# A change to a kernel

A Trainium2 kernel in raw Bass. Each change is traced through the code before it is run; then its result is given, and at the end why.

## The inputs

From the reference program:

~~~python
D_MODEL = 1024
BATCH = 1
SEQ = 512
DEPTH = 1
DEC_BATCH = 8
DEC_SEQ = 4
PAST_LEN = 4096
PAGE_SIZE = 128
HG_HEADS = 8
HG_DK = 128
HG_DV = 128
HG_WIDTH = HG_HEADS * HG_DK
HG_CHUNK = 64
SC_WIDTH = 1024
CONV_W = 3
N_GROUPS = 4
EXPERTS_PER_GROUP = 8
N_EXPERTS = N_GROUPS * EXPERTS_PER_GROUP
TOP_K = 2
D_EXPERT = 256
PLE_DIM = 256
EPS = 1e-6
IN_SIZES = (HG_WIDTH, HG_WIDTH, HG_WIDTH, HG_WIDTH, SC_WIDTH, SC_WIDTH, SC_WIDTH, D_MODEL, D_MODEL)
IN_COLS = 4 * HG_WIDTH + 3 * SC_WIDTH + 2 * D_MODEL
kernel_name = 'hgrn2_shortconv_hiermoe_ple_decode_step'
_drawn_inputs = setup_inputs
def setup_inputs(seed: int = 0) -> dict:
    key = jax.random.key(seed)
    ks = jax.random.split(key, 32)
    nrm = lambda k, shape, s=1.0: jax.random.normal(k, shape, jnp.float32) * s
    gain = lambda k, shape: 1.0 + 0.01 * jax.random.normal(k, shape, jnp.float32)
    return {
        'x_prompt': nrm(ks[0], (BATCH, SEQ, D_MODEL)),
        'x_sample': nrm(ks[1], (DEC_BATCH, DEC_SEQ, D_MODEL)),
        'state_hgrn': nrm(ks[2], (DEPTH, DEC_BATCH, HG_HEADS, HG_DK, HG_DV), 0.5),
        'state_conv': nrm(ks[3], (DEPTH, DEC_BATCH, CONV_W - 1, SC_WIDTH)),
        'p_prompt': nrm(ks[4], (DEPTH, BATCH, SEQ, PLE_DIM)),
        'p_sample': nrm(ks[5], (DEPTH, DEC_BATCH, DEC_SEQ, PLE_DIM)),
        'g_mix': gain(ks[6], (DEPTH, D_MODEL)),
        'w_in': nrm(ks[7], (DEPTH, D_MODEL, IN_COLS), D_MODEL ** -0.5),
        'hg_lower': nrm(ks[8], (DEPTH, HG_WIDTH)),
        'g_hg_out': gain(ks[9], (DEPTH, HG_WIDTH)),
        'w_br_a': nrm(ks[10], (DEPTH, HG_WIDTH, D_MODEL), HG_WIDTH ** -0.5),
        'w_conv': nrm(ks[11], (DEPTH, CONV_W, SC_WIDTH), CONV_W ** -0.5),
        'w_br_b': nrm(ks[12], (DEPTH, SC_WIDTH, D_MODEL), SC_WIDTH ** -0.5),
        'w_out': nrm(ks[13], (DEPTH, D_MODEL, D_MODEL), D_MODEL ** -0.5),
        'g_ffn': gain(ks[14], (DEPTH, D_MODEL)),
        'w_router_group': nrm(ks[15], (DEPTH, D_MODEL, N_GROUPS), D_MODEL ** -0.5),
        'b_router_group': nrm(ks[16], (DEPTH, N_GROUPS), 0.01),
        'w_router_expert': nrm(ks[17], (DEPTH, D_MODEL, N_EXPERTS), D_MODEL ** -0.5),
        'b_router_expert': nrm(ks[18], (DEPTH, N_EXPERTS), 0.01),
        'w_gate': nrm(ks[19], (DEPTH, N_EXPERTS, D_MODEL, D_EXPERT), D_MODEL ** -0.5),
        'w_up': nrm(ks[20], (DEPTH, N_EXPERTS, D_MODEL, D_EXPERT), D_MODEL ** -0.5),
        'w_down': nrm(ks[21], (DEPTH, N_EXPERTS, D_EXPERT, D_MODEL), D_EXPERT ** -0.5),
        'g_ple': gain(ks[22], (DEPTH, D_MODEL)),
        'w_ple_gate': nrm(ks[23], (DEPTH, D_MODEL, D_MODEL), D_MODEL ** -0.5),
        'w_ple_proj': nrm(ks[24], (DEPTH, PLE_DIM, D_MODEL), PLE_DIM ** -0.5),
        'g_final': gain(ks[25], (D_MODEL,)),
    }
def setup_inputs(seed=0):
    import zlib
    import numpy as np
    out = dict(_drawn_inputs(seed))
    spreads = {}
    factors = {'g_hg_out': 21.247,
     'b_router_expert': 9.715,
     'g_ple': 64.0,
     'g_final': 31.052,
     'g_ffn': 5.115,
     'b_router_group': 8.0}
    for name, (base, spread) in spreads.items():
        noise = np.random.default_rng([zlib.crc32(name.encode()), seed]).standard_normal(out[name].shape)
        drawn = base * np.exp(spread * noise) if base else spread * noise
        out[name] = __import__('jax').numpy.asarray(drawn.astype(out[name].dtype))
    for name, factor in factors.items():
        out[name] = (out[name] * factor).astype(out[name].dtype)
    return out
~~~

## The kernel

This version passes the check below. Parts that the changes do not touch are left out, as marked.

~~~python
from contextlib import ExitStack
import numpy as np
import concourse.bass as bass
from concourse import mybir
F32 = mybir.dt.float32
I32 = mybir.dt.int32
U32 = mybir.dt.uint32
U8 = mybir.dt.uint8
ALU = mybir.AluOpType
ACT = mybir.ActivationFunctionType
AX = mybir.AxisListType
P = 128
D = 1024
KT = D // P
TP = 512
NB, TB = 8, 4
TS = NB * TB
T = TP + TS
HF = T // 2
TOK = [128, 128, 128, 128, TS]
NT = len(TOK)
# ... lines 22 to 25 left out
NE, NG, EG = 32, 4, 8
DE = 256
PLE = 256
# ... lines 29 to 34 stand in the diff
MIX = [("hT", KT * T), ("X", GH * T), ("cum", GH * T), ("Q", GH * T), ("V", NT * 512), ("Kl", GH * T),
       ("Ql", GH * HF), ("A", GH * T), ("qc", GH * T), ("ktT", 5 * 512), ("U", GH * UW), ("C", KT * T),
       ("oT", KT * T), ("m", KT * T), ("S", GH * P), ("S0", 2 * NB * P), ("Vb", NB * P), ("tmp", 2 * T)]
# ... lines 38 to 81 left out
def layer(nc, a, o):
# ... lines 83 to 102 left out
    wo_chunk = len(chunks) - 2
# ... lines 104 to 129 left out
    with ExitStack() as ctx:
        def sb(name, shape, dt=F32):
            return ctx.enter_context(nc.sbuf_tensor(name, shape, dt))
        def sem(name):
            return ctx.enter_context(nc.semaphore(name))
        W = sb("weights", [P, 2, KT, 512])
        arena = sb("arena", [P, sum(s for _, s in MIX)])
        R, at = {}, 0
# ... lines 138 to 141 left out
        def area(off, size):
            return arena[:, off:off + size]
        hT = R["hT"].rearrange("p (k t) -> p k t", k=KT)
        X, cum, Q, A, qc, Kl = (R[k].rearrange("p (h t) -> p h t", h=GH) for k in ("X", "cum", "Q", "A", "qc", "Kl"))
        Ql = R["Ql"].rearrange("p (h t) -> p h t", h=GH)
        V = R["V"].rearrange("p (n d) -> p n d", n=NT)
# ... lines 148 to 153 left out
        S = R["S"].rearrange("p (c d) -> p c d", c=NC)
# ... lines 155 to 171 left out
        cst = sb("conv_hist", [P, KT, 16])
        ul = sb("conv_tail", [P, KT, 18])
# ... lines 174 to 178 left out
        tails = area(R["tmp@"], D)
        ew = [area(i * 6144, 6144) for i in range(2)]
        wgu = [e[:, 0:4096].rearrange("p (k n) -> p k n", k=KT) for e in ew]
        wdn = [e[:, 4096:6144].rearrange("p (k n) -> p k n", k=2) for e in ew]
        at = R["V@"] + NT * 512
        x1 = area(at, NT * D).rearrange("p (n d) -> p n d", n=NT)
        at += NT * D
        h2_at = at
        h2 = [area(at + i * D, D) for i in range(2)]
        h2T = area(at + 2 * D, D).rearrange("p (k t) -> p k t", k=KT)
# ... lines 189 to 194 stand in the diff
        squares = area(11 * D, D)
        assert 12 * D <= 2 * 6144
        at += 4 * D
        sg = [area(at + i * 256, 256) for i in range(2)]
        hid = [area(at + (2 + i) * 256, 256) for i in range(2)]
        hidT = [area(at + (4 + i) * 256, 256).rearrange("p (k t) -> p k t", k=2) for i in range(2)]
        at += 6 * 256
        yo = [area(at + i * D, D) for i in range(2)]
        at += 2 * D
        assert at <= R["oT@"]
        yk_at = [(4 + i) * D for i in range(7)] + [h2_at + i * D for i in range(3)]
        yk = [[area(yk_at[2 * t + k], D) for k in range(2)] for t in range(NT)]
        pt = area(R["C@"], NT * PLE).rearrange("p (n d) -> p n d", n=NT)
        pT = area(R["C@"] + NT * PLE, 2 * T).rearrange("p (k t) -> p k t", k=2)
        assert NT * PLE + 2 * T <= KT * T
        ppr = [area(R["oT@"] + t * D if t < 4 else R["m@"], D) for t in range(NT)]
        at = R["S@"]
        wpp = area(at, 2 * D).rearrange("p (k n) -> p k n", k=2)
# ... lines 213 to 220 left out
        tb = area(at, NE * 4).bitcast(I32).rearrange("p (e c) -> p e c", e=NE)
        at += NE * 4
        assert at <= R["tmp@"] + 2 * T
        at = R["hT@"] + 2 * 6144
# ... lines 225 to 229 left out
        oh = area(at + 136, 2 * NE).rearrange("p (k e) -> p k e", k=2)
        junk = area(at + 200, NE)
# ... lines 232 to 236 left out
        ftab = area(at + 414, 4).bitcast(I32)
        flag = area(at + 418, 1)[0:1].bitcast(I32)
# ... lines 239 to 245 stand in the diff
        tab_dram = nc.dram_tensor("route_table", [NE * RANKS, 4], I32).ap()
        tile_ready = [sem(f"tile_ready{p}") for p in range(2)]
# ... lines 248 to 267 left out
        pp_copied, gf_loaded = sem("ple_proj_copied"), sem("g_final_loaded")
        ple_w = sem("ple_gate_loaded")
# ... lines 270 to 289 left out
        def rsqrt(v, link, x, y, u):
            link(v.tensor_scalar(y.bitcast(I32), x.bitcast(I32), -0.5, float(0x5F3759DF), ALU.mult, ALU.add))
            for _ in range(3):
                link(v.tensor_tensor(u, y, y, ALU.mult))
                link(v.tensor_tensor(u, u, x, ALU.mult))
                link(v.tensor_scalar(u, u, -0.5, 1.5, ALU.mult, ALU.add))
                link(v.tensor_tensor(y, y, u, ALU.mult))
        def rstd(v, link, sums, r):
            link(v.tensor_scalar(sums, sums, 1.0 / D, EPS, ALU.mult, ALU.add))
# ... lines 299 to 303 left out
        def tok(t):
            return slice(t * P, t * P + TOK[t])
# ... lines 306 to 310 left out
        def lvq(l):
            hs = 64 >> l
# ... lines 313 to 322 stand in the diff
            @block.sync
            def _(sp):
                sp.dma_start(ident[:, :], a["c_ident"]).then_inc(id_loaded, 16)
                for t in range(NT):
                    src = a["x_prompt"][0, t * P:t * P + P, :] if t < 4 else a["x_sample"].rearrange("b t d -> (b t) d")
                    sp.dma_start(xt[0:TOK[t], t, :], src).then_inc(x_loaded[t], 16)
# ... lines 329 to 333 left out
                def load_chunk():
# ... lines 335 to 339 left out
                    sp.dma_start(W[:, c % 2], chunks[c][2].rearrange("(k p) n -> p k n", p=P)).then_inc(w_loaded[c % 2], 16)
# ... lines 341 to 348 left out
                for i, (kind, x) in enumerate(ev):
                    if n_chunk[0] < len(chunks) and first_use.get(n_chunk[0] - 1, len(ev)) == i:
                        load_chunk()
                    if (kind, x) == ("ga", 0):
# ... lines 353 to 357 left out
                        sp.dma_start(wpp, a["w_ple_proj"][0].rearrange("(k p) n -> p k n", p=P)).then_inc(p_loaded, 16)
                        for t in range(NT):
                            src = a["x_prompt"][0, t * P:t * P + P, :] if t < 4 else a["x_sample"].rearrange("b t d -> (b t) d")
                            sp.dma_start(x1[0:TOK[t], t, :], src).then_inc(x1_loaded, 16)
# ... lines 362 to 405 left out
            def _(act):
                step, d2a_n = Count(), Count()
                def link(ins):
                    ins.then_inc(act_step, 1)
                    act.wait_ge(act_step, step.next())
# ... lines 411 to 413 left out
                for kind, x in ev:
                    if kind == "xT":
                        n = TOK[x]
                        act.wait_ge(x_loaded[x], 16)
                        nc.scalar.activation(R["X"][0:n, 0:D], xt[0:n, x, :], ACT.Square, accum_out=ss[0:n, x:x + 1]).then_inc(a2d, 1)
                        act.wait_ge(a2d, x + 1)
                    elif kind == "fg":
# ... lines 421 to 425 left out
                        nc.scalar.activation(split(X[:, x % 4, :]), halves(b), ACT.Copy).then_inc(freed, 1)
                    elif kind in ("q", "og"):
                        b, freed = waits_tile(act, kind, x)
                        from_dve()
                        nc.scalar.activation(split(tmp[:, x % 2, :]), halves(b), ACT.Tanh, scale=0.5).then_inc(a2d, 1)
                    elif kind == "v":
                        b, freed = waits_tile(act, kind, x)
                        g, t = x
# ... lines 434 to 440 stand in the diff
                        nc.scalar.activation(Kl, qc, ACT.Ln, bias=eps[:, 1:2]).then_inc(a2d, 1)
                        from_dve()
# ... lines 443 to 450 left out
                    elif kind == "kT":
                        for h in range(GH):
                            b, freed = full(act, ("kT", x, h))
                            nc.scalar.activation(ktT[:, h], ps[:, b, :].rearrange("p (c d) -> p c d", c=NC),
                                                 ACT.Copy).then_inc(freed, 1)
                        b, freed = full(act, ("kTs", x))
                        nc.scalar.activation(ktTs[0:TS], ps[0:TS, b, :].rearrange("p (h d) -> p h d", h=GH),
                                             ACT.Copy).then_inc(freed, 1)
# ... lines 459 to 467 left out
                    elif kind == "stB":
                        b, freed = full(act, ("o", x))
                        nc.scalar.activation(oT[:, x, 0:TP], ps[:, b, :], ACT.Copy).then_inc(freed, 1)
                        b, freed = full(act, ("os", x))
                        nc.scalar.activation(oT[:, x, TP:T], ps[:, b, 0:TS], ACT.Copy).then_inc(freed, 1)
                    elif kind == "cc":
                        b, freed = waits_tile(act, kind, x)
                        nc.scalar.activation(split(C[:, x, :]), halves(b), ACT.Copy).then_inc(freed, 1)
                    elif kind == "ch":
# ... lines 477 to 479 left out
                        nc.scalar.activation(u[:, 2:2 + TP], C[:, x, 0:TP], ACT.Copy).then_inc(a2d, 1)
                        us = u[:, 2 + TP:UW].rearrange("p (b t) -> p b t", b=NB)
                        nc.scalar.activation(us[:, :, 2:2 + TB], C[:, x, TP:T].rearrange("p (b t) -> p b t", b=NB),
                                             ACT.Copy).then_inc(a2d, 1)
                        nc.scalar.activation(us[:, :, 0:2], cst[:, x, :].rearrange("p (b t) -> p b t", b=NB),
                                             ACT.Copy).then_inc(a2d, 1)
                        nc.scalar.activation(ul[:, x, 0:2], C[:, x, TP - 2:TP], ACT.Copy).then_inc(a2d, 1)
                        nc.scalar.activation(ul[:, x, 2:18].rearrange("p (b t) -> p b t", b=NB),
                                             C[:, x, TP:T].rearrange("p (b t) -> p b t", b=NB)[:, :, 2:4],
                                             ACT.Copy).then_inc(a2d, 1)
                    elif kind == "stat":
                        if x % 2:
                            from_dve()
                            for j in (x - 1, x):
                                b, freed = waits_tile(act, kind, j)
                                nc.scalar.activation(split(tmp[:, j % 2, :]), halves(b), ACT.Ln, bias=eps[:, 0:1],
                                                     scale=1.0 / P).then_inc(freed, 1)
                    elif kind == "norm":
                        for j in (x - 1, x):
                            after_tile(act, "stat", j)
                            nc.scalar.activation(tmp[:, j % 2, :], tmp[:, j % 2, :], ACT.Exp, scale=-0.5).then_inc(a2d, 1)
                    elif kind in ("gb", "ga"):
                        b, freed = waits_tile(act, kind, x)
                        from_dve()
                        nc.scalar.activation(split(SG[:, x % 4, :]), halves(b), ACT.Tanh, scale=0.5).then_inc(freed, 1)
                    elif kind == "pT":
                        act.wait_ge(pt_ready, x + 1)
                        nc.scalar.activation(pT[:, :, tok(x)], ps[:, 4 + x % 4, 0:2 * P].rearrange("p (k t) -> p k t", k=2)[:, :, 0:TOK[x]],
                                             ACT.Copy).then_inc(pt_copied, 1)
            @block.vector
            def _(dve):
                v = nc.vector
                step, a2d_n = Count(), Count()
                def link(ins):
                    ins.then_inc(dve_step, 1)
                    dve.wait_ge(dve_step, step.next())
# ... lines 516 to 531 left out
                for kind, x in ev:
                    if kind == "xT":
# ... lines 534 to 542 left out
                        if x == 0:
# ... lines 544 to 546 left out
                            v.tensor_copy(cst[:, :, :], ps[:, 5, 0:128].rearrange("p (k c) -> p k c", k=KT)).then_inc(rows_freed, 1)
# ... lines 548 to 552 left out
                    elif kind == "gates":
# ... lines 554 to 561 left out
                        v.scalar_tensor_tensor(R["qc"], R["X"], -1.0, R["X"], ALU.mult, ALU.min).then_inc(d2a, 1)
# ... lines 563 to 566 left out
                        for h in range(GH):
                            for c in range(NC):
                                s = slice(c * P, c * P + P)
                                v.tensor_tensor_scan(cum[:, h, s], ones[:, :], qc[:, h, s], 0.0, ALU.mult,
                                                     ALU.add).then_inc(dve_step, 1)
                                step.next()
                            v.tensor_tensor_scan(cum[:, h, TP:T], keep[:, :], qc[:, h, TP:T], 0.0, ALU.mult,
                                                 ALU.add).then_inc(dve_step, 1)
# ... lines 575 to 671 left out
                    elif kind == "stB":
# ... lines 673 to 676 left out
                        for i in range(2):
                            b, freed = full(dve, ("si", x, i))
                            y = S0[:, s, 4 * i:4 * i + 4, :]
                            v.tensor_tensor(y, y, ps[:, b, :].rearrange("p (b d) -> p b d", b=4), ALU.add).then_inc(freed, 1)
# ... lines 681 to 736 left out
                    elif kind == "ya":
                        b, freed = waits_tile(dve, kind, x)
                        link(v.tensor_tensor(split(SG[:, x % 4, :]), split(SG[:, x % 4, :]), halves(b), ALU.mult))
                        v.tensor_tensor(m[:, x, :], m[:, x, :], SG[:, x % 4, :], ALU.add).then_inc(freed, 1)
                        after_tile(dve, kind, x)
            @block.tensor
            def _(pe):
                mm, tr = nc.tensor.matmul, nc.tensor.transpose
# ... lines 745 to 760 left out
                for kind, x in ev:
# ... lines 762 to 773 left out
                    elif kind in COL and kind != "v" or kind in ("yb", "ya"):
# ... lines 775 to 777 left out
                        if (kind, x) == ("yb", 0):
                            for j in range(KT):
                                after_tile(pe, "cb", j)
                        if (kind, x) == ("ya", 0):
                            for j in range(KT):
# ... lines 783 to 785 left out
                        src = {"yb": C, "ya": oT}.get(kind, hT)
                        col = (x % 4) * P
                        for k in range(KT):
                            for s in range(2):
                                ins = mm(ps[:, b + s, 0:HF], W[:, c % 2, k, col:col + P], src[:, k, s * HF:s * HF + HF],
                                         start=(k == 0), stop=(k == KT - 1))
                        ins.then_inc(tile_ready[n % 2], 1)
                    elif kind == "v":
                        g, t = x
# ... lines 795 to 802 stand in the diff
                        if x:
                            pe.wait_ge(tails_ready, 1)
# ... lines 805 to 813 left out
                    elif kind == "sc":
                        pe.wait_ge(lev_ready, 2 * (LEV * x[0] + x[1] + 1))
                        hs = 64 >> x[1]
                        for h in range(GH):
                            b = empty(("sc", x, h))
                            for c in range(NC):
                                ins = mm(ps[:, b, 64 * c:64 * c + 64], Kl[:, h, c * P:c * P + P], Ql[:, h, 64 * c:64 * c + 64],
# ... lines 821 to 894 left out
        x1_ready, r_ready, h2_ready = sem("x1_ready"), sem("rstd_ready"), sem("h2_ready")
        h2_out = [sem(f"h2_out{i}") for i in range(2)]
        wo_ready, h2t_ready, h2t_copied, lg_ready = sem("wo_ready"), sem("h2t_ready"), sem("h2t_copied"), sem("logits_ready")
# ... lines 898 to 903 left out
        def load_expert(sp, e, s):
            gate = a["w_gate"][0][bass.ds(e, 1)].rearrange("e (k p) n -> p (e k) n", p=P)
            up = a["w_up"][0][bass.ds(e, 1)].rearrange("e (k p) n -> p (e k) n", p=P)
            sp.dma_start(wgu[s][:, :, 0:DE], gate).then_inc(gu_loaded[s], 16)
            sp.dma_start(wgu[s][:, :, DE:2 * DE], up).then_inc(gu_loaded[s], 16)
        def load_down(sp, e, s):
            down = a["w_down"][0][bass.ds(e, 1)].rearrange("e (k p) n -> p (e k) n", p=P)
            sp.dma_start(wdn[s][:, :, :], down).then_inc(dn_loaded[s], 16)
        with nc.Block() as block:
            @block.sync
            def _(sp):
                for s in range(2):
                    load_expert(sp, s, s)
# ... lines 917 to 924 stand in the diff
                sp.wait_ge(rec_out, 16 * 2 * NT)
                sp.dma_start(tb[0:CAP], tab_dram.rearrange("(e r) c -> r e c", r=RANKS)[0:CAP]).then_inc(tab_in, 16)
# ... lines 927 to 932 left out
            def _(pool):
# ... lines 934 to 938 left out
                for t in range(NT):
                    pool.wait_ge(rec_ready, t + 1)
                    for k in range(2):
                        n = TOK[t]
# ... lines 943 to 947 left out
            def _(pe):
                mm, tr = nc.tensor.matmul, nc.tensor.transpose
                c0, c1 = wo_chunk, wo_chunk + 1
                def project(t, cols):
                    n, b = TOK[t], 2 * (t % 2)
                    if t >= 2:
# ... lines 954 to 960 stand in the diff
                    n = TOK[t]
                    pe.wait_ge(h2_ready, t + 1)
                    if t:
                        pe.wait_ge(h2t_copied, t)
                    else:
                        pe.wait_ge(pp_copied, 2)
                    for k in range(KT):
                        ins = tr(ps[:, 4 + k // 4, (k % 4) * P:(k % 4) * P + n], h2[t % 2][0:n, k * P:k * P + P], ident[0:n, 0:n])
                    ins.then_inc(h2t_ready, 1)
# ... lines 970 to 974 left out
                    for k in range(KT):
                        ins = mm(ps[0:n, 6, 0:36], h2T[:, k, 0:n], wr[:, k, :], start=(k == 0), stop=(k == KT - 1))
                    ins.then_inc(lg_ready, 1)
                def rank(t):
                    n = TOK[t]
                    pe.wait_ge(m_ready, t + 1)
                    for u in range(t):
                        mm(ps[0:n, 7, 0:NE], ones[:, 0:n], M[:, u, :], start=(u == 0), stop=False)
                    mm(ps[0:n, 7, 0:NE], tri[0:n, 0:n], M[0:n, t, :], start=(t == 0), stop=True).then_inc(rank_ready, 1)
                for s, c in enumerate((c0, c1)):
                    pe.wait_ge(w_loaded[c % 2], 16 * (c // 2 + 1))
                    for t in range(2):
                        project(t, (s,))
# ... lines 988 to 1001 stand in the diff
                        rank(t)
                    if t + 1 < NT:
                        route(t + 1)
                for u in range(NT):
                    ins = mm(ps[:, 5, 0:NE], ones[0:TOK[u], :], M[0:TOK[u], u, :], start=(u == 0), stop=(u == NT - 1))
                ins.then_inc(rank_ready, 1)
                pe.wait_ge(pp_copied, 3)
                ple_proj(pe, 4, 2)
            @block.scalar
            def _(act):
                step = Count()
                def link(ins):
                    ins.then_inc(step2["act"], 1)
                    act.wait_ge(step2["act"], step.next())
                def norm(t):
                    n = TOK[t]
                    act.wait_ge(x1_ready, t + 1)
                    if t >= 2:
                        act.wait_ge(h2_out[t % 2], 16 * (t // 2))
                        act.wait_ge(h2t_ready, t - 1)
                    nc.scalar.activation(h2[t % 2][0:n, :], x1[0:n, t, :], ACT.Square, accum_out=ss[0:n, t:t + 1]).then_inc(r_ready, 1)
                def turned(t):
                    n = TOK[t]
                    act.wait_ge(h2t_ready, t + 1)
                    if t:
                        act.wait_ge(lg_ready, t)
                    nc.scalar.activation(h2T[:, :, 0:n], ps[:, 4:6, :].rearrange("p s (k t) -> p (s k) t", k=4)[:, :, 0:n],
# ... lines 1029 to 1036 stand in the diff
                norm(1)
                turned(0)
                for t in range(NT):
                    n = TOK[t]
# ... lines 1041 to 1052 left out
            def _(dve):
                v = nc.vector
                step = Count()
                def link(ins):
                    ins.then_inc(step2["dve"], 1)
                    dve.wait_ge(step2["dve"], step.next())
# ... lines 1059 to 1061 left out
                for k in range(2):
                    link(v.tensor_copy(rec[:, :, k, 0], tokno))
                    link(v.tensor_scalar(rec[:, :, k, 1], tokno, float(k * T), None, ALU.add))
                link(v.memset(g8, -3.0e38))
                def residual(t):
# ... lines 1067 to 1073 stand in the diff
                    rstd(v, link, ss[0:n, t:t + 1], rs[0:n, t:t + 1])
                    v.scalar_tensor_tensor(h2[t % 2][0:n, :], x1[0:n, t, :], rs[0:n, t:t + 1], gffn[0:n, :], ALU.mult,
                                           ALU.mult).then_inc(h2_ready, 1)
                def choose(t):
                    n = TOK[t]
                    dve.wait_ge(lg_ready, t + 1)
                    L = lg[0:n, :]
                    link(v.tensor_tensor(L, ps[0:n, 6, 0:36], rb[0:n, :], ALU.add))
# ... lines 1082 to 1089 left out
                    link(v.tensor_reduce(sel[0:n, :], own[0:n].rearrange("p g e -> p e g"), AX.X, ALU.add))
# ... lines 1091 to 1098 left out
                    v.tensor_tensor(M[0:n, t, :], oh[0:n, 0, :], oh[0:n, 1, :], ALU.add).then_inc(m_ready, 1)
                def place(t):
# ... lines 1101 to 1107 left out
                    link(v.tensor_reduce(rf[0:n, 13:15], before[0:n], AX.X, ALU.add))
                    link(v.scalar_tensor_tensor(slot[0:n, t, :], rf[0:n, 7:9], float(RANKS), rf[0:n, 13:15], ALU.mult, ALU.add))
# ... lines 1110 to 1121 left out
                link(v.tensor_reduce(rf[:, 15:16], ps[:, 5, 0:NE], AX.X, ALU.max))
                link(v.tensor_scalar(flag, rf[0:1, 15:16], float(CAP), None, ALU.is_gt))
        gathered = [sem(f"gathered{i}") for i in range(2)]
# ... lines 1125 to 1130 stand in the diff
        vstep = sem("expert_dve_step")
        with nc.Block() as block:
            @block.sync
            def _(sp):
                sp.wait_ge(gu_ready, 1)
                load_expert(sp, 2, 0)
                with sp.Fori(0, NE // 2 - 2) as i:
# ... lines 1138 to 1143 left out
                sp.wait_ge(gu_ready, NE - 2)
                load_expert(sp, NE - 1, 1)
                for e in (NE - 3, NE - 2):
# ... lines 1147 to 1150 left out
            def _(pool):
                zero, bound = pool.to_reg(0), pool.alloc_register("bound")
                def gather(e, s, first=False):
                    if not first:
                        pool.wait_ge(t_ready, e - 1)
                    nc.gpsimd.tensor_copy(gidx[s][0:CAP], tb[0:CAP, bass.ds(e, 1), 0]).then_inc(g_idx, 1)
# ... lines 1157 to 1161 left out
                def scatter(e, s):
                    pool.wait_ge(yo_a, e + 1)
                    pool.wait_ge(yo_v, e + 1)
                    nc.gpsimd.tensor_copy(sidx[s][0:CAP], tb[0:CAP, bass.ds(e, 1), 1]).then_inc(s_idx, 1)
# ... lines 1166 to 1180 left out
                for s in range(2):
                    pool.wait_ge(y_out[s], 16 * (NE // 2))
# ... lines 1183 to 1185 left out
            def phases(eng, prologue, body):
# ... lines 1187 to 1192 left out
                body(NE - 2, 0, True, False)
                body(NE - 1, 1, False, False)
            @block.tensor
            def _(pe):
                mm, tr = nc.tensor.matmul, nc.tensor.transpose
                def turn(e, s, n):
# ... lines 1199 to 1201 left out
                    for k in range(KT):
                        r = CAP if k else P
                        ins = tr(ps[:, k // 4, (k % 4) * P:(k % 4) * P + r], xg[s][0:r, k * P:k * P + P], ident[0:r, 0:r])
                    ins.then_inc(t_ready, 1)
                def gate_up(e, s, n):
                    pe.wait_ge(gu_loaded[s], n)
                    pe.wait_ge(t_cp_a, e + 1)
# ... lines 1209 to 1215 stand in the diff
                    i16 = lambda add: 16 * (half + add) if half is not None else 8 * (e - s) + 16 * add
                    pe.wait_ge(hid_ready, e + 1)
                    for k in range(2):
                        r = CAP if k else P
# ... lines 1220 to 1226 left out
                    pe.wait_ge(dn_loaded[s], i16(1))
                    pe.wait_ge(ht_copied, e + 1)
                    wait_for(pe, yo_a, e)
# ... lines 1230 to 1236 stand in the diff
                    turn(0, 0, 16)
                    turn(1, 1, 16)
                    gate_up(0, 0, 32)
                phases(pe, prologue, body)
            @block.scalar
            def _(act):
                def copy_t(e, s):
                    act.wait_ge(t_ready, e + 1)
                    wait_for(act, gu_ready, e - 1)
                    nc.scalar.activation(xgT[s][:, 0:4, 0:CAP], ps[:, 0, :].rearrange("p (k t) -> p k t", k=4)[:, :, 0:CAP],
                                         ACT.Copy).then_inc(t_cp_a, 1)
                def gate(e, s):
# ... lines 1249 to 1254 stand in the diff
                    nc.scalar.activation(yo[s][0:CAP, 0:512], ps[0:CAP, 4, :], ACT.Copy).then_inc(yo_a, 1)
                def body(e, s, more, more2):
                    if more:
# ... lines 1258 to 1267 left out
            def _(dve):
                v = nc.vector
                def copy_t(e, s):
                    dve.wait_ge(t_ready, e + 1)
                    wait_for(dve, gu_ready, e - 1)
                    v.tensor_copy(xgT[s][:, 4:8, 0:CAP], ps[:, 1, :].rearrange("p (k t) -> p k t", k=4)[:, :, 0:CAP]).then_inc(t_cp_v, 1)
                def gate(e, s):
                    dve.wait_ge(tanh_done, e + 1)
                    v.tensor_scalar(sg[s][0:CAP], sg[s][0:CAP], 0.5, 0.5, ALU.mult, ALU.add).then_inc(vstep, 1)
# ... lines 1277 to 1289 stand in the diff
                    v.tensor_copy(hidT[s][:, :, 0:CAP], ps[:, 6, 0:DE].rearrange("p (k t) -> p k t", k=2)[:, :, 0:CAP]).then_inc(ht_copied, 1)
                    if more:
# ... lines 1292 to 1302 left out
        f_t, f_tc, f_gu, f_tanh, f_hid, f_ht, f_hc, f_dn, f_yo, f_v = (sem("more_" + n) for n in (
            "transposed", "copied", "gate_up", "tanh", "hid", "hidT", "hidT_copied", "down", "rows", "dve_step"))
        BLOCKS = (T - CAP + P - 1) // P
        with nc.If(over > 0):
            with nc.Block() as block:
                @block.sync
                def _(sp):
                    def blocks(e):
                        for b in range(BLOCKS):
                            if not (isinstance(e, int) and b == 0):
                                sp.wait_ge(f_y, 16 * BLOCKS * e + 16 * b)
                            if b == 0:
                                one = bass.ds(e, 1)
                                sp.dma_start(wgu[0][:, :, 0:DE], a["w_gate"][0][one].rearrange("e (k p) n -> p (e k) n", p=P)).then_inc(f_w, 16)
                                sp.dma_start(wgu[0][:, :, DE:2 * DE], a["w_up"][0][one].rearrange("e (k p) n -> p (e k) n", p=P)).then_inc(f_w, 16)
                                sp.dma_start(wdn[0], a["w_down"][0][one].rearrange("e (k p) n -> p (e k) n", p=P)).then_inc(f_w, 16)
                                sp.wait_ge(f_w, 48 * e + 48)
                            sp.dma_start(ftab, tab_dram[bass.ds(RANKS * e + P * b + CAP, P), :]).then_inc(f_tab, 16)
# ... lines 1321 to 1323 left out
                    sp.wait_ge(f_y, 16 * BLOCKS * NE)
# ... lines 1325 to 1339 left out
                def _(pe):
                    mm, tr = nc.tensor.matmul, nc.tensor.transpose
# ... lines 1342 to 1361 left out
                def _(act):
                    with act.Fori(0, NE * BLOCKS) as j:
                        act.wait_ge(f_gu, j + 1)
                        nc.scalar.activation(sg[0], ps[:, 2, 0:DE], ACT.Tanh, scale=0.5).then_inc(f_tanh, 1)
                @block.vector
                def _(dve):
                    v = nc.vector
                    with dve.Fori(0, NE * BLOCKS) as j:
                        dve.wait_ge(f_t, j + 1)
                        v.tensor_copy(xgT[0], ps[:, 0:2, :].rearrange("p s (k t) -> p (s k) t", k=4)).then_inc(f_tc, 1)
                        dve.wait_ge(f_tanh, j + 1)
                        v.tensor_scalar(sg[0], sg[0], 0.5, 0.5, ALU.mult, ALU.add).then_inc(f_v, 1)
                        dve.wait_ge(f_v, 2 * j + 1)
                        v.tensor_tensor(sg[0], sg[0], ps[:, 2, 0:DE], ALU.mult).then_inc(f_v, 1)
# ... lines 1376 to 1379 left out
                        v.tensor_copy(hidT[0], ps[:, 6, 0:DE].rearrange("p (k t) -> p k t", k=2)).then_inc(f_hc, 1)
                        dve.wait_ge(f_dn, j + 1)
                        v.tensor_copy(yo[0].rearrange("p (s d) -> p s d", s=2), ps[:, 4:6, :]).then_inc(f_yo, 1)
# ... lines 1383 to 1385 left out
        pg_ready, tanh3, x3_ready, r4_ready, out_ready = (sem(n) for n in (
# ... lines 1387 to 1389 left out
        with nc.Block() as block:
            @block.sync
            def _(sp):
                for t in range(NT):
                    for k in range(2):
                        r0 = k * T + t * P
                        sp.dma_start(yk[t][k][0:TOK[t], :], y_dram[r0:r0 + TOK[t], :]).then_inc(y_in[t], 16)
# ... lines 1397 to 1404 left out
            def _(pe):
                mm, tr = nc.tensor.matmul, nc.tensor.transpose
                def turn(t):
                    n = TOK[t]
# ... lines 1409 to 1411 left out
                    for k in range(KT):
# ... lines 1413 to 1415 left out
                for t in range(NT):
                    n, b = TOK[t], 2 + 2 * (t % 2)
                    if t >= 2:
                        pe.wait_ge(x3_ready, t - 1)
# ... lines 1420 to 1426 stand in the diff
                    if t + 2 < NT:
                        turn(t + 2)
            @block.scalar
            def _(act):
                def rms(t, done):
                    n = TOK[t]
# ... lines 1433 to 1439 left out
                for t in range(NT):
                    n, b = TOK[t], 2 + 2 * (t % 2)
                    if t + 2 < NT:
                        norm2(t + 2)
# ... lines 1444 to 1451 stand in the diff
            def _(dve):
                v = nc.vector
                step = Count()
                def link(ins):
                    ins.then_inc(step3["dve"], 1)
                    dve.wait_ge(step3["dve"], step.next())
                def experts_in(t):
                    n, x = TOK[t], x1[0:TOK[t], t, :]
                    dve.wait_ge(y_in[t], 32)
                    link(v.tensor_tensor(x, x, yk[t][0][0:n, :], ALU.add))
                    v.tensor_tensor(x, x, yk[t][1][0:n, :], ALU.add).then_inc(x2_ready, 1)
# ... lines 1463 to 1467 left out
                def turned(t):
                    n = TOK[t]
# ... lines 1470 to 1472 left out
                    v.tensor_tensor(h3T[t % 2][:, :, 0:n], ps[:, 0:2, :].rearrange("p s (k t) -> p (s k) t", k=4)[:, :, 0:n],
# ... lines 1474 to 1477 left out
                turned(1)
                for t in range(NT):
# ... lines 1480 to 1486 stand in the diff
                    if t + 2 < NT:
                        turned(t + 2)
# ... lines 1489 to 1520 left out
    arrays, ins, outs = {}, {}, {}
# ... lines 1522 to 1532 left out
~~~

## The check

Each version is built for the chip and then run in the instruction-level simulator with its race detector on. The run must end, and the outputs must be finite and agree with the reference within bounds. A version can fail by a data race, a semaphore race, a deadlock, NaN or inf, wrong values, a read of memory that it has not written, or a refusal by the build. The simulator fills memory that was never written with NaN and refuses most reads of bytes that still belong to an earlier tile.

## Change 1, to the kernel above

~~~diff
--- before.py
+++ after.py
@@ -29,6 +29,7 @@
 EPS = 1e-6
 CAP = 64
 RANKS = 640
+UP = 64
 FAR = 1 << 20
 UW = 2 + TP + NB * (TB + 2)
 COL = dict(q=0, fg=1024, v=2048, og=3072, cb=4096, cc=5120, ch=6144, ga=7168, gb=8192)
@@ -189,6 +190,7 @@
         at += 3 * D
         xg = [area(at + i * D, D) for i in range(2)]
         xgT = [area(at + (2 + i) * D, D).rearrange("p (k t) -> p k t", k=KT) for i in range(2)]
+        moved = area(at + 2 * D, 512)
         h3 = [area(at + i * D, D) for i in range(2)]
         h3T = [area(at + (2 + i) * D, D).rearrange("p (k t) -> p k t", k=KT) for i in range(2)]
         s3, out3 = [area(i * D, D) for i in range(2)], [area((2 + i) * D, D) for i in range(2)]
@@ -239,7 +241,8 @@
         expj = area(at + 420, 4)
         own = area(at + 424, NG * EG).rearrange("p (g e) -> p g e", g=NG)
         before = area(at + 456, 2 * NE).rearrange("p (k e) -> p k e", k=2)
-        assert at + 456 + 2 * NE <= R["V@"] + NT * 512
+        up = [area(at + 456 + 2 * NE + i * DE, DE) for i in range(2)]
+        assert at + 456 + 2 * NE + 2 * DE <= R["V@"] + NT * 512
         ps = ctx.enter_context(nc.psum_tensor("ps", [P, 8, 512], F32))
         h2_dram = nc.dram_tensor("h2_rows", [T, D], F32).ap()
         y_dram = nc.dram_tensor("expert_rows", [2 * T, D], F32).ap()
@@ -313,10 +316,13 @@
             if hs <= 2:
                 return Ql.rearrange("p h (b i) -> p (h b) i", i=hs)
             return Ql[:, :, 0:256].rearrange("p h (b i) -> p h b i", i=hs)
+        def at_half(t, c):
+            u = UP * c if TOK[t] <= UP else 0
+            return slice(u, u + TOK[t])
         def ple_proj(pe, t, b):
             for k in range(2):
                 for c in range(2):
-                    ins = nc.tensor.matmul(ps[0:TOK[t], b + c, :], pT[:, k, tok(t)], wpp[:, k, 512 * c:512 * c + 512],
+                    ins = nc.tensor.matmul(ps[at_half(t, c), b + c, :], pT[:, k, tok(t)], wpp[:, k, 512 * c:512 * c + 512],
                                            start=(k == 0), stop=(k == 1))
             ins.then_inc(pp_ready, 1)
         with nc.Block() as block:
@@ -434,7 +440,11 @@
                         if g:
                             for bank in (("o", 3), ("os", 3), ("si", 3, 0), ("si", 3, 1)):
                                 full(act, bank)
-                        nc.scalar.activation(V[0:TOK[t], t, :], ps[0:TOK[t], b, :], ACT.Copy).then_inc(freed, 1)
+                        if TOK[t] <= UP:
+                            link(nc.scalar.activation(V[0:TOK[t], t, 0:256], ps[0:TOK[t], b, 0:256], ACT.Copy))
+                            nc.scalar.activation(V[0:TOK[t], t, 256:512], ps[UP:UP + TOK[t], b, 0:256], ACT.Copy).then_inc(freed, 1)
+                        else:
+                            nc.scalar.activation(V[0:TOK[t], t, :], ps[0:TOK[t], b, :], ACT.Copy).then_inc(freed, 1)
                     elif kind == "gates":
                         from_dve()
                         link(nc.scalar.activation(qc, qc, ACT.Exp))
@@ -795,8 +805,13 @@
                         c = chunk_of[kind, x]
                         pe.wait_ge(w_loaded[c % 2], 16 * (c // 2 + 1))
                         for k in range(KT):
-                            ins = mm(ps[0:TOK[t], b, :], hT[:, k, tok(t)], W[:, c % 2, k, :], start=(k == 0),
-                                     stop=(k == KT - 1))
+                            if TOK[t] <= UP:
+                                for u in range(2):
+                                    ins = mm(ps[u * UP:u * UP + TOK[t], b, 0:256], hT[:, k, tok(t)],
+                                             W[:, c % 2, k, 256 * u:256 * u + 256], start=(k == 0), stop=(k == KT - 1))
+                            else:
+                                ins = mm(ps[0:TOK[t], b, :], hT[:, k, tok(t)], W[:, c % 2, k, :], start=(k == 0),
+                                         stop=(k == KT - 1))
                         ins.then_inc(tile_ready[n % 2], 1)
                     elif kind == "kT":
                         pe.wait_ge(kt_ready, x + 1)
@@ -917,8 +932,9 @@
                     load_down(sp, s, s)
                 sp.dma_start(gfin, a["g_final"].unsqueeze(0).to_broadcast([P, D])).then_inc(gf_loaded, 16)
                 for t in range(NT):
+                    if t == NT - 1:
+                        sp.wait_ge(wo_ready, NT)
                     for c in range(2) if t == NT - 1 else ():
-                        sp.wait_ge(*((h2t_ready, NT - 1), (wo_ready, NT))[c])
                         sp.dma_start(W[:, (wo_chunk + c) % 2], a["w_ple_gate"][0][:, 512 * c:512 * c + 512].rearrange("(k p) n -> p k n", p=P)).then_inc(ple_w, 16)
                     sp.wait_ge(h2_ready, t + 1)
                     sp.dma_start(h2_dram[tok(t), :], h2[t % 2][0:TOK[t], :]).then_inc(h2_out[t % 2], 16)
@@ -954,7 +970,7 @@
                         pe.wait_ge(x1_ready, t - 1)
                     for k in range(KT):
                         for s in cols:
-                            ins = mm(ps[0:n, b + s, :], m[:, k, tok(t)], W[:, (c0 + s) % 2, k, :], start=(k == 0), stop=(k == KT - 1))
+                            ins = mm(ps[at_half(t, s), b + s, :], m[:, k, tok(t)], W[:, (c0 + s) % 2, k, :], start=(k == 0), stop=(k == KT - 1))
                     if 1 in cols:
                         ins.then_inc(wo_ready, 1)
                 def route(t):
@@ -988,14 +1004,14 @@
                 route(0)
                 for t in range(NT):
                     if 0 < t < NT - 1:
-                        project(t + 1, (1,))
+                        project(t + 1, (1,) if t + 1 < NT - 1 else (0, 1))
                         rank(t)
-                    if t + 2 < NT:
+                    if t + 2 < NT - 1:
                         project(t + 2, (0,))
-                    elif t == 3:
+                    if t == 3:
                         pe.wait_ge(x1_ready, 4)
                         ple_proj(pe, 2, 2)
-                    else:
+                    if t == 4:
                         pe.wait_ge(x1_ready, 5)
                         ple_proj(pe, 3, 0)
                     if t in (0, NT - 1):
@@ -1029,8 +1045,11 @@
                                          ACT.Copy).then_inc(h2t_copied, 1)
                 def keep_ple(t, b):
                     act.wait_ge(pp_ready, t + 1)
-                    nc.scalar.activation(ppr[t][0:TOK[t], :].rearrange("p (s d) -> p s d", s=2), ps[0:TOK[t], b:b + 2, :],
-                                         ACT.Copy).then_inc(pp_copied, 1)
+                    for c in range(2):
+                        ins = nc.scalar.activation(ppr[t][0:TOK[t], 512 * c:512 * c + 512], ps[at_half(t, c), b + c, :], ACT.Copy)
+                        if c == 0:
+                            link(ins)
+                    ins.then_inc(pp_copied, 1)
                 keep_ple(0, 4)
                 keep_ple(1, 6)
                 norm(0)
@@ -1067,7 +1086,12 @@
                     n, b = TOK[t], 2 * (t % 2)
                     dve.wait_ge(wo_ready, t + 1)
                     y = x1[0:n, t, :].rearrange("p (s d) -> p s d", s=2)
-                    v.tensor_tensor(y, y, ps[0:n, b:b + 2, :], ALU.add).then_inc(x1_ready, 1)
+                    if n <= UP:
+                        link(v.tensor_copy(moved[0:n], ps[at_half(t, 1), b + 1, :]))
+                        link(v.tensor_tensor(y[:, 0], y[:, 0], ps[0:n, b, :], ALU.add))
+                        v.tensor_tensor(y[:, 1], y[:, 1], moved[0:n], ALU.add).then_inc(x1_ready, 1)
+                    else:
+                        v.tensor_tensor(y, y, ps[0:n, b:b + 2, :], ALU.add).then_inc(x1_ready, 1)
                 def scaled(t):
                     n = TOK[t]
                     dve.wait_ge(r_ready, t + 1)
@@ -1125,6 +1149,7 @@
         g_idx, s_idx = sem("gather_index"), sem("scatter_index")
         t_ready, t_cp_a, t_cp_v = sem("xg_transposed"), sem("xgT_copied_act"), sem("xgT_copied_dve")
         gu_ready, tanh_done, hid_ready = sem("gate_up_ready"), sem("tanh_done"), sem("hid_ready")
+        up_copied = sem("up_copied")
         ht_ready, ht_copied, dn_ready = sem("hidT_ready"), sem("hidT_copied"), sem("down_ready")
         yo_a, yo_v = sem("rows_copied_act"), sem("rows_copied_dve")
         y_out = [sem(f"expert_rows_out{i}") for i in range(2)]
@@ -1209,7 +1234,9 @@
                     pe.wait_ge(t_cp_v, e + 1)
                     wait_for(pe, hid_ready, e - 1)
                     for k in range(KT):
-                        ins = mm(ps[0:CAP, 2 + s, :], xgT[s][:, k, 0:CAP], wgu[s][:, k, :], start=(k == 0), stop=(k == KT - 1))
+                        for u in range(2):
+                            ins = mm(ps[u * UP:u * UP + CAP, 2 + s, 0:DE], xgT[s][:, k, 0:CAP], wgu[s][:, k, u * DE:u * DE + DE],
+                                     start=(k == 0), stop=(k == KT - 1))
                     ins.then_inc(gu_ready, 1)
                 def body(e, s, more, more2):
                     half = (e - s) // 2 if isinstance(e, int) else None
@@ -1230,7 +1257,7 @@
                     wait_for(pe, yo_v, e)
                     for k in range(2):
                         for c in range(2):
-                            ins = mm(ps[0:CAP, 4 + c, :], hidT[s][:, k, 0:CAP], wdn[s][:, k, 512 * c:512 * c + 512], start=(k == 0),
+                            ins = mm(ps[c * UP:c * UP + CAP, 4 + c, :], hidT[s][:, k, 0:CAP], wdn[s][:, k, 512 * c:512 * c + 512], start=(k == 0),
                                      stop=(k == 1))
                     ins.then_inc(dn_ready, 1)
                 def prologue():
@@ -1249,6 +1276,7 @@
                     act.wait_ge(gu_ready, e + 1)
                     wait_for(act, hid_ready, e - 1)
                     nc.scalar.activation(sg[s][0:CAP], ps[0:CAP, 2 + s, 0:DE], ACT.Tanh, scale=0.5).then_inc(tanh_done, 1)
+                    nc.scalar.activation(up[s][0:CAP], ps[UP:UP + CAP, 2 + s, 0:DE], ACT.Copy).then_inc(up_copied, 1)
                 def rows_out(e, s, n):
                     act.wait_ge(dn_ready, e + 1)
                     wait_for(act, y_out[s], n)
@@ -1277,13 +1305,14 @@
                     dve.wait_ge(vstep, 2 * e + 1)
                     v.tensor_tensor(sg[s][0:CAP], sg[s][0:CAP], ps[0:CAP, 2 + s, 0:DE], ALU.mult).then_inc(vstep, 1)
                     dve.wait_ge(vstep, 2 * e + 2)
+                    dve.wait_ge(up_copied, e + 1)
                     wait_for(dve, ht_ready, e - 1)
                     v.scalar_tensor_tensor(hid[s][0:CAP], sg[s][0:CAP], tb[0:CAP, bass.ds(e, 1), 2].bitcast(F32),
-                                           ps[0:CAP, 2 + s, DE:2 * DE], ALU.mult, ALU.mult).then_inc(hid_ready, 1)
+                                           up[s][0:CAP], ALU.mult, ALU.mult).then_inc(hid_ready, 1)
                 def rows_out(e, s, n):
                     dve.wait_ge(dn_ready, e + 1)
                     wait_for(dve, y_out[s], n)
-                    v.tensor_copy(yo[s][0:CAP, 512:1024], ps[0:CAP, 5, :]).then_inc(yo_v, 1)
+                    v.tensor_copy(yo[s][0:CAP, 512:1024], ps[UP:UP + CAP, 5, :]).then_inc(yo_v, 1)
                 def body(e, s, more, more2):
                     dve.wait_ge(ht_ready, e + 1)
                     wait_for(dve, dn_ready, e - 1)
@@ -1420,7 +1449,7 @@
                     pe.wait_ge(h3t_copied, t + 1)
                     for k in range(KT):
                         for c in range(2):
-                            ins = mm(ps[0:n, b + c, :], h3T[t % 2][:, k, 0:n], W[:, (wo_chunk + c) % 2, k, :], start=(k == 0), stop=(k == KT - 1))
+                            ins = mm(ps[at_half(t, c), b + c, :], h3T[t % 2][:, k, 0:n], W[:, (wo_chunk + c) % 2, k, :], start=(k == 0), stop=(k == KT - 1))
                         if k == 0 and t == 0:
                             turn(1)
                     ins.then_inc(pg_ready, 1)
@@ -1444,8 +1473,9 @@
                     act.wait_ge(pg_ready, t + 1)
                     if t >= 2:
                         act.wait_ge(x3_ready, t - 1)
-                    nc.scalar.activation(s3[t % 2][0:n, :].rearrange("p (s d) -> p s d", s=2), ps[0:n, b:b + 2, :], ACT.Tanh,
-                                         scale=0.5).then_inc(tanh3, 1)
+                    for c in range(2):
+                        nc.scalar.activation(s3[t % 2][0:n, 512 * c:512 * c + 512], ps[at_half(t, c), b + c, :], ACT.Tanh,
+                                             scale=0.5).then_inc(tanh3, 1)
                     act.wait_ge(x3_ready, t + 1)
                     rms(t, r4_ready)
             @block.vector
@@ -1480,7 +1510,7 @@
                     n, x = TOK[t], x1[0:TOK[t], t, :]
                     if t + 2 < NT:
                         experts_in(t + 2)
-                    dve.wait_ge(tanh3, t + 1)
+                    dve.wait_ge(tanh3, 2 * t + 2)
                     s = s3[t % 2][0:n, :]
                     link(v.scalar_tensor_tensor(s, s, 1.0, ppr[t][0:n, :], ALU.add, ALU.mult))
                     v.scalar_tensor_tensor(x, s, 0.5, x, ALU.mult, ALU.add).then_inc(x3_ready, 1)
~~~

### Trace

1. Hunks in order.
- `UP = 64` is a new constant.
- `moved` is a 512-column arena area at `at + 2 * D`, the start of `xgT[0]`.
- `up` is two 256-column areas behind `before`; the assert grows by `2 * DE`.
- `at_half(t, c)` gives partitions 0.. or 64.. for tiles of at most 64 tokens, and `ple_proj` uses it.
- ACT `v`: the 32-row tile is copied as two halves from bank b, the first under `link`.
- PE `v`: two column halves go to partitions 0:32 and 64:96 of bank b.
- Sync: both `w_ple_gate` loads now follow `wo_ready >= NT`.
- `project` output uses `at_half`; the PE schedule moves both halves of tile 4 into trip 3.
- `keep_ple`: two copies, the first linked.
- `residual`: a three-instruction path for tile 4 through `moved`.
- New semaphore `up_copied`.
- `gate_up`: gate at 0:64, up at 64:128, bank 2+s, columns 0:256. Down projection: second half at 64:128 of bank 5.
- ACT `gate` copies up into `up[s]`; DVE `gate` waits and reads it; DVE `rows_out` reads 64:128.
- Last block: `at_half` output, two Tanh with `tanh3` each, the wait becomes `2 * t + 2`.

2. Arena space for `up`. With four heads per group (`X[:, x % 4, :]`), X, cum and Q are 2176 columns each and hT is 8*544 = 4352, so V@ = 10880 and V ends at 13440. `at` = 12288 if the unseen lines 225 to 229 leave it alone. `up` spans 12808 to 13320, and 13320 <= 13440 holds the assert. Expert weights end at 12288, x1 begins at 13440. Neither touches it.

3. Does `moved` hit something live? Relative to V's end, x1 takes 0..5120, h2 and h2T 5120..8192, xg 8192..10240, so `moved` is 10240..10752. Kl, Ql, A, qc, ktT sum to 2176+1088+2176+2176+2560 = 10176, so it lies in U, whose convolution use is in the first block. C@ is at 12424, so `pt` and `pT` are clear. `xgT` is written only from the third block on. Only `residual(4)` uses `moved`, and its own copy writes it first.

4. The `v` matmuls. Tile 4: lhsT has 32 columns, outputs `ps[0:32, b, 0:256]` and `ps[64:96, b, 0:256]`, interleaved over k with `start=(k == 0)` for each. Does the second start clear the first group's bits? The Trainium skill's PSUM page makes the zero region bank times the quadrants written, and calls groups in different quadrants of one bank independent. Quadrant 0 and quadrant 2 differ. W columns 256u..256u+255 meet V columns 256u on the ACT side. The first copy is completed through `link` before the second increments `freed`, so V is whole when `freed` rises. `link` only waits on ACT's own increment, so no cycle arises.

5. PE schedule in block two, by hand.
- Before the loop: tiles 0 and 1, column 0 then column 1; `wo_ready` = 2.
- t=0: project(2,(0)), rank(0), route(1).
- t=1: project(2,(1)), rank(1), project(3,(0)), route(2). `wo_ready` = 3.
- t=2: project(3,(1)), rank(2), nothing for 4 < 4, route(3). `wo_ready` = 4.
- t=3: project(4,(0,1)), rank(3), ple_proj(2,2), route(4). `wo_ready` = 5.
- t=4: ple_proj(3,0), rank(4).

Every tile gets both halves once. project(4) writes banks 0 and 1 after `x1_ready` >= 3, that is after tile 2 was read. ple_proj(2,2) overwrites banks 2, 3 after `x1_ready` 4; ple_proj(3,0) overwrites 0, 1 after `x1_ready` 5; ple_proj(4,2) after `pp_copied` 3.

6. Is W safe now that column 0 of tile 4 is later? The old `h2t_ready` wait would have been too early, but it is gone: `sp.wait_ge(wo_ready, NT)` precedes both loads, and `wo_ready` 5 is attached to the last matmul of project(4,(0,1)); matmuls complete in program order. Could this deadlock? PE reaches that point needing `x1_ready` 3, ranks and route(3); these need h2 of tile 3, whose `h2_out` DMAs are for t=0 and 1, already issued by sync before its t=4 wait. No cycle.

7. `residual(4)`: n=32, b=0. `moved[0:32]` takes `ps[64:96, 1, :]`, linked; `y[:, 0]` adds bank 0, linked; `y[:, 1]` adds `moved`. Both SBUF inputs of the last add start at partition 0, and only one PSUM input appears per instruction. `x1_ready` rises once, on the last.

8. `keep_ple`: ppr halves read `ps[at_half(t, c), b + c, :]`, matching ple_proj. The first is linked, the second carries `pp_copied` once, so counts 2 and 3 keep their meaning.

9. Experts. e=0: gate_up writes bank 2, partitions 0:64 and 64:128. Quadrants 0,1 and 2,3 are disjoint, so the starts do not disturb each other. ACT Tanh reads 0:64, then Copy reads 64:128 into `up[0]`. DVE waits `up_copied` 1, then forms hid. e=2: ACT waits `hid_ready` >= 1 before rewriting `up[0]`, so expert 0's read is done; PE waits the same before rewriting bank 2, and `hid_ready` 1 itself followed `up_copied` 1, so ACT's read is covered as well. e=31: `up_copied` reaches 32, one per gate call, same form as `tanh_done`.

10. Can ACT's Copy collide with DVE? After `tanh_done`, DVE multiplies with `ps[0:CAP, 2 + s, 0:DE]` while ACT may still read `ps[UP:UP + CAP, 2 + s, 0:DE]`: one bank, two engines at once. ACT is in quadrants 2 and 3, DVE in 0 and 1. The skill's PSUM page reports same-bank pairs in different quadrants running clean and counts collision per bank and quadrant. A checker by whole bank would object; by the stated rule there is no conflict.

11. Operands of the new hid: sg, tb scalar and `up`, all SBUF, all starting at partition 0, so no quadrant mismatch. `load_expert` assigns a local `up`, inside its own function, which leaves the outer list intact.

12. Down: c=0 to bank 4 at 0:64, read by ACT; c=1 to bank 5 at 64:128, read by DVE `ps[UP:UP + CAP, 5, :]`. The `yo_a` and `yo_v` waits before reuse stay. The overflow block has its own matmuls and reads full partitions; it is untouched.

13. Last block: tile 4, b=2; bank 3 at 64:96 is read into s3 rows 0:32, columns 512:1024. `tanh3` runs 2, 4, ..., 10 against waits 2t+2 = 2..10, so DVE sees both halves. PE reuse waits `x3_ready`, which follows both. Any other `tanh3` waiter would be in omitted lines; none is printed.

14. Partition shifts 64 to 0 occur on ACT (32 and 64 rows) and DVE (32 and 64 rows), all at quadrant starts; the skill describes per-operand start quadrants for the Vector engine and does not state a ban for either.

15. Weighing. No printed line yields a race, wrong half or missing wait. The riskiest access is ACT's `up` copy beside DVE's multiply in bank 2+s, closed by `ps[UP:UP + CAP, ...]` being in other quadrants. Smaller risk sits in the enlarged assert and the omitted lines. The forecast is a pass.

Verdict before the run: it passes the check (chance of passing: 83 in 100).

### Result

The version passed the check.

## Why change 1 passed

A near version failed with a data race:

~~~text
RaceCondition: Single-core race (core 0)
READ(weights) without proper synchronization with prior op WRITE(weights) that updates ple_gate_loaded to 16, but this READ only waited on ple_gate_loaded >= 0. The prior op is SDMA packets on HWDGE queue of SP (qSPDynamicHW) engines 0,1,2,3,4,5,6,7,8,9,10,11,12,13,14,15 (#90 on engine 0).
Prior Instruction I-4317 :  SP DMACopy wait:S[h2t_ready]>=4 out=[dt.float32@weights_set:[[8192, 128], [512, 8], [1, 512]]] in=[dt.float32@in_w_ple_gate_set:[[1024, 128], [131072, 8], [1, 512]]] queue=qSPDynamicHW mode=Copy oob_is_err=True cce_op=AluOpType.bypass single_packet=False ant_dge_precooked=True  update:S[ple_gate_loaded]+=16
[cut]
~~~

From that version to this one:

~~~diff
--- before.py
+++ after.py
@@ -933,6 +933,7 @@
                 sp.dma_start(gfin, a["g_final"].unsqueeze(0).to_broadcast([P, D])).then_inc(gf_loaded, 16)
                 for t in range(NT):
+                    if t == NT - 1:
+                        sp.wait_ge(wo_ready, NT)
                     for c in range(2) if t == NT - 1 else ():
-                        sp.wait_ge(*((h2t_ready, NT - 1), (wo_ready, NT))[c])
                         sp.dma_start(W[:, (wo_chunk + c) % 2], a["w_ple_gate"][0][:, 512 * c:512 * c + 512].rearrange("(k p) n -> p k n", p=P)).then_inc(ple_w, 16)
                     sp.wait_ge(h2_ready, t + 1)
@@ -1008,10 +1009,8 @@
                     if t + 2 < NT - 1:
                         project(t + 2, (0,))
-                    elif t + 2 < NT:
-                        pass
-                    elif t == 3:
+                    if t == 3:
                         pe.wait_ge(x1_ready, 4)
                         ple_proj(pe, 2, 2)
-                    else:
+                    if t == 4:
                         pe.wait_ge(x1_ready, 5)
                         ple_proj(pe, 3, 0)
~~~

The easiest place to break is the refill of `W` with `w_ple_gate`. The change moves column 0 of tile 4 into `project(t + 1, (1,) if t + 1 < NT - 1 else (0, 1))` at t=3. `route(3)`, whose transposes raise `h2t_ready` to 4, is issued at t=2, before that projection. So 4 no longer means that the weights of `wo_chunk` have been read for the last time. In the starting kernel `project(t + 2, (0,))` ran at t=2 ahead of `route(3)`, which made the same wait sufficient.

This version waits `sp.wait_ge(wo_ready, NT)` before both loads. The fifth `wo_ready` is attached to the last matmul of `project(4, (0, 1))`, and the Trainium skill's TensorE page has matmuls complete in program order.

The near version kept `h2t_ready` for c=0. Its message shows DMACopy I-4317 waiting `h2t_ready>=4` while a READ of `weights` had waited only on `ple_gate_loaded >= 0`. The reader is cut; it is likely tile 4's column 0 matmuls. The deciding rule, from the code: the refill must wait for a count raised after the last read. The other differing lines, around `elif t + 2 < NT: pass`, select the same calls for every t from 0 to 4.

The trace in hindsight. The forecast was right. Step 6 decided it, with step 5's schedule: it says the old `h2t_ready` wait "would have been too early", which is the near version's race, and closes it with `wo_ready` 5. Step 2 rested on left-out lines 225 to 229 for `at`, and step 13 left unprinted waiters on `tanh3` open. Step 14 rested on a missing ban for the shift from partition 64 to 0. The pass settles these for the build and simulator, along with step 10's doubt whether the checker would object to ACT and DVE in different quadrants of one bank. A chip run was not run; for the bank question the PSUM page's measurements speak.

To carry over. When matmuls are moved later in a queue, recheck every wait that used another instruction's count as a stand-in for their last read of a weight buffer, and find the count that is raised after the moved reads.
